# A change to a kernel

A Trainium2 kernel in raw Bass. Each change is traced through the code before it is run; then its result is given, and at the end why.

## The inputs

From the reference program:

~~~python
D_MODEL = 1024
BATCH = 1
SEQ = 256
DEPTH = 1
D_MIX = D_MODEL
D_POOL = D_MIX // 2
POOL_WINDOWS = (2, 4, 8, 16)
N_POOL_GROUPS = len(POOL_WINDOWS)
POOL_GROUP = D_POOL // N_POOL_GROUPS
D_ATTN = D_MIX - D_POOL
HEAD_DIM = 64
N_HEADS = D_ATTN // HEAD_DIM
DILATED_PATTERNS = ((128, 1), (512, 4), (2048, 16))
Q_BLOCK = 128
N_EXPERTS = 32
TOP_K = 4
D_EXPERT = D_MODEL
SWIGLU_LIMIT = 7.0
SWIGLU_ALPHA = 1.702
EPS = 1e-5
NEG_INF = -1e30
kernel_name = 'hybrid_pool_dilated_attn_moe'
_drawn_inputs = setup_inputs
def setup_inputs(seed: int = 0) -> dict:
    key = jax.random.key(seed)
    ks = jax.random.split(key, 14)
    f32 = jnp.float32
    d_in = D_POOL + 3 * D_ATTN
    nrm = lambda k, shape, scale: jax.random.normal(k, shape, f32) * scale
    return {
        'x': nrm(ks[0], (BATCH, SEQ, D_MODEL), 1.0),
        'g_mix': 1.0 + nrm(ks[1], (DEPTH, D_MODEL), 0.02),
        'w_in': nrm(ks[2], (DEPTH, D_MODEL, d_in), D_MODEL ** -0.5),
        'w_pool': nrm(ks[3], (DEPTH, N_POOL_GROUPS, POOL_GROUP, POOL_GROUP), POOL_GROUP ** -0.5),
        'pool_scale': 1.0 + nrm(ks[4], (DEPTH, D_POOL), 0.02),
        'w_out': nrm(ks[5], (DEPTH, D_MIX, D_MODEL), D_MIX ** -0.5),
        'g_ffn': 1.0 + nrm(ks[6], (DEPTH, D_MODEL), 0.02),
        'w_router': nrm(ks[7], (DEPTH, D_MODEL, N_EXPERTS), D_MODEL ** -0.5),
        'b_router': nrm(ks[8], (DEPTH, N_EXPERTS), 0.01),
        'w_gu': nrm(ks[9], (DEPTH, N_EXPERTS, D_MODEL, 2 * D_EXPERT), D_MODEL ** -0.5),
        'b_gu': nrm(ks[10], (DEPTH, N_EXPERTS, 2 * D_EXPERT), 0.01),
        'w_down': nrm(ks[11], (DEPTH, N_EXPERTS, D_EXPERT, D_MODEL), D_EXPERT ** -0.5),
        'b_down': nrm(ks[12], (DEPTH, N_EXPERTS, D_MODEL), 0.01),
        'g_final': 1.0 + nrm(ks[13], (D_MODEL,), 0.02),
    }
def setup_inputs(seed=0):
    import zlib
    import numpy as np
    out = dict(_drawn_inputs(seed))
    spreads = {}
    factors = {'b_gu': 8.0, 'b_down': 8.0, 'g_final': 2.745}
    for name, (base, spread) in spreads.items():
        noise = np.random.default_rng([zlib.crc32(name.encode()), seed]).standard_normal(out[name].shape)
        drawn = base * np.exp(spread * noise) if base else spread * noise
        out[name] = __import__('jax').numpy.asarray(drawn.astype(out[name].dtype))
    for name, factor in factors.items():
        out[name] = (out[name] * factor).astype(out[name].dtype)
    return out
~~~

## The kernel

This version passes the check below. Parts that the changes do not touch are left out, as marked.

~~~python
from contextlib import ExitStack
import concourse.bass as bass
import numpy as np
from concourse import mybir
F32 = mybir.dt.float32
F32R = mybir.dt.float32r
I32 = mybir.dt.int32
U32 = mybir.dt.uint32
ALU = mybir.AluOpType
ACT = mybir.ActivationFunctionType
AX = mybir.AxisListType
P = 128
T, D = 256, 1024
TT = T // P
DC = D // P
DP = 512
DA = 512
H, HD = 8, 64
WINDOWS = (2, 4, 8, 16)
PATTERNS = ((128, 1), (512, 4), (2048, 16))
E, K, FE = 32, 4, 1024
LIMIT, ALPHA, EPS = 7.0, 1.702, 1e-5
NEG = -1e30
SLOTS = 64
PAD = 16
# ... lines 26 to 32 stand in the diff
ITER_U = 2 * (GU_U + DN_U)
PRE_U = GU_U
PAIRS = E // 2
_AT, _n = {}, 0
for _name, _w in (("ident", P), ("earlier", P), ("ones", P), ("slots", SLOTS), ("experts", E),
# ... lines 38 to 41 left out
def constants():
# ... lines 43 to 48 left out
    put("earlier", r[:, None] < r[None, :])
    put("ones", np.ones((P, P)))
    put("slots", np.tile(np.arange(SLOTS) + 1, (P, 1)))
    put("experts", np.tile(np.arange(E), (P, 1)))
    put("limits", np.tile([SLOTS, 2 * SLOTS, 3 * SLOTS, T], (P, 1)))
    diff = np.arange(T)[:, None] - np.arange(T)[None, :]
# ... lines 55 to 60 left out
def hybrid_layer(nc, x, g_mix, w_in, w_pool, pool_scale, w_out, g_ffn, w_router, b_router,
                 w_gu, b_gu, w_down, b_down, g_final, consts, out):
    KB = 1024
    with ExitStack() as ctx:
        def sem(name):
            return ctx.enter_context(nc.semaphore(name))
# ... lines 67 to 69 left out
        def at(name, shape, dt, off):
            size = 4
            for s in shape[1:]:
                size *= s
            assert off + size <= arena_bytes, (name, off, size)
            return nc.alloc_sbuf_tensor_at(name, shape, dt, offset=base + off)
        W = PAD + T
        raw = at("raw", [P, RAW, 2, UW], F32, 0)
        acc = at("acc", [P, TT, D], F32, 160 * KB)
# ... lines 79 to 87 left out
        biasT = at("biasT", [P, 2 * DC, E], F32, 180 * KB)
        comb2 = at("comb2", [P, TT, P], F32, 182 * KB)
        h2 = at("h2", [P, TT, D], F32, 184 * KB)
        disp = at("disp", [P, TT, 2, SLOTS], F32, 192 * KB + 256)
        gated = at("gated", [P, TT, 2, 2, SLOTS], F32, 193 * KB + 256)
        gfin = at("gfin", [P, D], F32, 128 * KB)
        outs = at("outs", [P, TT, D], F32, 168 * KB)
        junk3 = [at(f"junk3{t}", [P, D], F32, (184 + 4 * t) * KB) for t in range(TT)]
        win = at("win", [P, 2, DC, HALF], F32, 0)
        winl = at("winl", [P, 2, DC, HALF], F32R, 0)
        winh = at("winh", [P, 2, DC, HALF], F32R, 64 * KB)
        wout = at("wout", [P, DC, D], F32, 128 * KB)
        woutl = at("woutl", [P, DC, D], F32R, 128 * KB)
# ... lines 101 to 116 stand in the diff
        qT = at("qT", [P, 4, T], F32, 188 * KB + 256)
        kT = at("kT", [P, 4, T], F32, 192 * KB + 256)
        vau = at("vau", [P, TT, H, HD + 1], F32, 197 * KB)
        prT = at("prT", [P, 3 * H, P], F32, 168 * KB)
        bgu = at("bgu", [E, 2 * FE], F32, 168 * KB)
        junk2 = [at(f"junk2{t}", [P, D], F32, (184 + 4 * t) * KB) for t in range(TT)]
        h2T = at("h2T", [P, DC, T], F32, 128 * KB)
        onehot = at("onehot", [P, TT, K, E], F32, 195 * KB + 256)
        weighted = at("weighted", [P, TT, K, E], F32, 183 * KB)
        top = [0]
        def small(name, shape, dt=F32):
            size = 4
            for s in shape[1:]:
# ... lines 130 to 132 left out
        top[0] = 197 * KB + 4 * TT * H * (HD + 1)
        cst = small("cst", [P, N_CONST])
        wrt = small("wrt", [P, DC, E])
        rsb = small("rsb", [P, T])
        brt = small("brt", [P, E])
        vecT = small("vecT", [P, 2 * DC + 4])
# ... lines 139 to 148 left out
        lg = small("lg", [P, TT, E])
# ... lines 150 to 157 left out
        mask = small("mask", [P, TT, E])
        comb = small("comb", [P, TT, E])
        ssqh = small("ssqh", [P, 2])
        rank = small("rank", [P, TT, E])
        most = small("most", [P, 1])
# ... lines 163 to 167 left out
        assert top[0] <= 197 * KB + 4 * TT * H * (HD + 1)
        ps = ctx.enter_context(nc.psum_tensor("ps", [P, 8, 512], F32))
# ... lines 170 to 172 left out
        def c_(name, rows=P):
            lo, hi = _AT[name]
            return cst[0:rows, lo:hi]
        def bc(ap, *dims):
            return ap.broadcast_to(list(dims))
        x_loaded = [sem(f"x_loaded{t}") for t in range(TT)]
# ... lines 179 to 185 stand in the diff
        gT_loaded, gfin_loaded = sem("gT_loaded"), sem("gfin_loaded")
        out_weighted, out_ready = sem("out_weighted"), [sem(f"out_ready{t}") for t in range(TT)]
        stored = sem("stored")
        squares, inv_ready, rstd_ready, scaled = sem("squares"), sem("inv_ready"), sem("rstd_ready"), sem("scaled")
        dve_step, pool_step = sem("dve_step"), sem("pool_step")
        vec_turned, vec_ready = sem("vec_turned"), sem("vec_ready")
        x_turned, hTh_ready, hTl_ready = sem("x_turned"), sem("hTh_ready"), sem("hTl_ready")
        win_high, win_low, ymix_dve = (
            [sem(f"win_high{h}") for h in range(2)], [sem(f"win_low{h}") for h in range(2)], sem("ymix_dve"))
        diag_ready, rsb_turned, rsb_ready = sem("diag_ready"), sem("rsb_turned"), sem("rsb_ready")
        q_summed, u_summed, k_summed = sem("q_summed"), sem("u_summed"), sem("k_summed")
        win_used, q_ready, k_ready, u_ready, v_ready = (
            sem("win_used"), sem("q_ready"), sem("k_ready"), sem("u_ready"), sem("v_ready"))
        windows_summed, means_ready = sem("windows_summed"), sem("means_ready")
        pads_ready, pooled_ready, ypool_done, ypool_high, ypool_ready = (
            sem("pads_ready"), sem("pooled_ready"), sem("ypool_done"), sem("ypool_high"), sem("ypool_ready"))
        scores, masked, max_ready, exp_done = sem("scores"), sem("masked"), sem("max_ready"), sem("exp_done")
        probs_turned, prT_act, prT_dve, attended, yat_ready, yat_turned, ymix_ready = (
            sem("probs_turned"), sem("prT_act"), sem("prT_dve"), sem("attended"), sem("yat_ready"),
            sem("yat_turned"), sem("ymix_ready"))
        half_added, wrt_scaled = sem("half_added"), sem("wrt_scaled")
        projected, h2_turned, h2T_act, h2T_dve, logits = (
            sem("projected"), sem("h2_turned"), sem("h2T_act"), sem("h2T_dve"), sem("logits"))
        top_ready, exp4_done, mask_ready, ranked, comb_ready, comb_turned = (
            sem("top_ready"), sem("exp4_done"), sem("mask_ready"), sem("ranked"), sem("comb_ready"),
            sem("comb_turned"))
        rounds_ready, ysc_zeroed, dispT_zeroed, comb2_zeroed = (
            sem("rounds_ready"), sem("ysc_zeroed"), sem("dispT_zeroed"), sem("comb2_zeroed"))
        unit_used = sem("unit_used")
        bias_turned, biasT_ready, bias_added = sem("bias_turned"), sem("biasT_ready"), sem("bias_added")
        gu_copied, outputs_ready = sem("gu_copied"), sem("outputs_ready")
        gu_turned, gate_clipped, up_clipped = sem("gu_turned"), sem("gate_clipped"), sem("up_clipped")
        sig_done, gsig_done, act_ready = sem("sig_done"), sem("gsig_done"), sem("act_ready")
        first_disp, disp_ready, gated_ready, gathered, xT_ready = (
            sem("first_disp"), sem("disp_ready"), sem("gated_ready"), sem("gathered"), sem("xT_ready"))
        pair_copied, disp_turned, dispT_ready = sem("pair_copied"), sem("disp_turned"), sem("dispT_ready")
        scattered, added, pair_taken = sem("scattered"), sem("added"), sem("pair_taken")
# ... lines 223 to 231 left out
        def _(sp):
            sp.dma_start(cst[:, 0:P], consts[:, 0:P]).then_inc(ident_loaded, 16)
            for t in range(TT):
                sp.dma_start(acc[:, t, :], x[0, t * P:(t + 1) * P, :]).then_inc(x_loaded[t], 16)
            for h in range(2):
                for c in range(DC):
                    sp.dma_start(win[:, h, c, :], w_in[0, c * P:(c + 1) * P, h * HALF:(h + 1) * HALF]).then_inc(
                        win_loaded[h][c], 16)
                    if h == 0 and c == 1:
                        sp.dma_start(cst[:, P:N_CONST], consts[:, P:N_CONST]).then_inc(const_loaded, 16)
            sp.dma_start(wrt[:], w_router[0].rearrange("(c p) e -> p c e", p=P)).then_inc(router_loaded, 16)
# ... lines 243 to 251 stand in the diff
                    src = w_gu[0, bass.ds(e, 1), 2 * first * P:2 * (first + 1) * P, :].rearrange(
                        "a (p r) n -> p (a r n)", r=2)
                else:
                    u = first - GU_U
                    src = w_down[0, bass.ds(e, 1), 4 * u * P:4 * (u + 1) * P, :].rearrange(
                        "a (p r) n -> p (a r n)", r=4)
                sp.dma_start(dst, src).then_inc(raw_loaded[s], 16)
            sp.wait_ge(u_summed, 1)
            sp.dma_start(wpool[:], w_pool[0].rearrange("g c d -> c g d")).then_inc(wpool_loaded, 16)
# ... lines 261 to 277 stand in the diff
            last_two = sp.snap(sp.value_load(further[0:1, 0:1], min_val=0, max_val=T // SLOTS - 1) * (PAIRS // 2) + (PAIRS // 2 - 1))
            def iteration(j, half, last):
                i = j * 2 + half
                a = pair_of(i) * 2
                nxt = pair_of(i + 1) * 2
                for k in range(EARLY, ITER_U + (0 if last else EARLY)):
# ... lines 284 to 286 left out
                    sp.wait_ge(unit_used, i * ITER_U + PRE_U + at_ - RAW + 1)
                    s = buffer(half, at_)
                    if k < GU_U + DN_U:
                        load(a, k, s)
                    elif k < 2 * GU_U + DN_U:
                        load(nxt, k - GU_U - DN_U, s)
                    elif k < ITER_U:
                        load(a + 1, k - GU_U - DN_U, s)
                    else:
                        load(nxt + 1, k - ITER_U, s)
            with sp.Fori(0, last_two) as j:
# ... lines 298 to 301 left out
            for t in (1, 0):
                sp.wait_ge(out_ready[t], 1)
                sp.dma_start(out[0, t * P:(t + 1) * P, :], outs[:, t, :]).then_inc(stored, 16)
            sp.wait_ge(stored, 16 * TT)
        @block.gpsimd
        def _(pool):
            steps = [0]
            def link(ins):
# ... lines 310 to 317 stand in the diff
            link(pool.tensor_tensor(wsA[:, :, 1:W], uT[:, :, 1:W], uT[:, :, 0:W - 1], ALU.add))
            link(pool.tensor_tensor(wsB[:, 1:4, 3:W], wsA[:, 1:4, 3:W], wsA[:, 1:4, 1:W - 2], ALU.add))
            link(pool.tensor_tensor(wsA[:, 2:4, 7:W], wsB[:, 2:4, 7:W], wsB[:, 2:4, 3:W - 4], ALU.add))
            pool.tensor_tensor(wsB[:, 3:4, 15:W], wsA[:, 3:4, 15:W], wsA[:, 3:4, 7:W - 8], ALU.add).then_inc(windows_summed, 1)
            pool.wait_ge(windows_summed, 1)
            for g, w in enumerate(WINDOWS):
                ins = pool.tensor_tensor(pooled[:, g, 0:PAD], (wsA, wsB)[g % 2][:, g, PAD:2 * PAD],
                                         c_("invcount")[:, g * PAD:(g + 1) * PAD], ALU.mult)
            link(ins)
            pool.wait_ge(means_ready, 1)
            pool.tensor_tensor(pooled[:], pooled[:], uT[:, :, PAD:W], ALU.subtract).then_inc(pooled_ready, 1)
            pool.wait_ge(attended, 2)
            pool.memset(ysc[:, 0, :], 0.0).then_inc(ysc_zeroed, 1)
            pool.wait_ge(projected, 3)
# ... lines 332 to 336 left out
            last_pair = pool.snap(pool.value_load(further[0:1, 0:1], min_val=0, max_val=T // SLOTS - 1) * PAIRS + (PAIRS - 1))
            pool.wait_ge(gfin_loaded, 16)
            pool.wait_ge(added, last_pair * 4 + 6 + TT)
            pool.tensor_tensor(outs[:, 0, :], acc[:, 0, :], gfin[:], ALU.mult).then_inc(out_weighted, 1)
        @block.scalar
        def _(act):
            act.dma_start(vecs[0:DC, :], g_mix.rearrange("a (c p) -> (a c) p", p=P)).then_inc(vec_loaded, 16)
            act.dma_start(vecs[DC:DC + 4, :], pool_scale.rearrange("a (c p) -> (a c) p", p=P)).then_inc(vec_loaded, 16)
            act.dma_start(vecs[DC + 4:2 * DC + 4, :], g_ffn.rearrange("a (c p) -> (a c) p", p=P)).then_inc(vec_loaded, 16)
            act.wait_ge(ident_loaded, 16)
            act.activation(scrap[:, 0:1], c_("ident")[:, 0:1], ACT.Sqrt)
            def win_part(h, c):
                act.wait_ge(win_loaded[h][c], 16)
                act.activation(winh[:, h, c, :], win[:, h, c, :], ACT.Copy).then_inc(win_high[h], 1)
            def turned_high(b):
                act.wait_ge(x_turned, b + 1)
                for c in (2 * b, 2 * b + 1):
                    ins = act.activation(hTh[:, c, :], ps[:, b, (c % 2) * T:(c % 2 + 1) * T], ACT.Copy,
                                         scale=vecT[:, c:c + 1])
# ... lines 356 to 365 left out
            for t in range(TT):
                act.wait_ge(x_loaded[t], 16)
                act.activation(junk[t][:], acc[:, t, :], ACT.Square, accum_out=ssq[:, t:t + 1]).then_inc(squares, 1)
# ... lines 369 to 374 left out
                win_part(1, c)
            act.activation(scrap[:, 1:2], c_("ident")[:, 0:1], ACT.Exp)
            act.wait_ge(q_summed, 1)
# ... lines 378 to 387 stand in the diff
                for s in range(H):
                    ins = act.activation(sm[:, s, :], sm[:, s, :], ACT.Exp, bias=nmx[:, tile, s:s + 1])
                ins.then_inc(exp_done, 1)
            act.wait_ge(windows_summed, 1)
# ... lines 392 to 399 stand in the diff
            act.activation(vau[:, 1, :, 0:HD], ps[:, 3, :].rearrange("p (h d) -> p h d", h=H), ACT.Copy,
                           scale=rs[:, 1:2]).then_inc(v_ready, 1)
            for n in (0, 2, 4):
                act.wait_ge(probs_turned, n + 1)
                act.activation(prT[:, 4 * n:4 * n + 4, :].rearrange("p a b -> p (a b)"), ps[:, 4 + n % 4, :],
                               ACT.Copy).then_inc(prT_act, 1)
# ... lines 406 to 418 stand in the diff
                act.wait_ge(inv_ready, t + 2)
                act.activation(rs[:, t:t + 1], inv[:, t:t + 1], ACT.Sqrt).then_inc(rstd_ready, 1)
                act.wait_ge(rstd_ready, t + 2)
                act.activation(h2[:, t, :], acc[:, t, :], ACT.Copy, scale=rs[:, t:t + 1]).then_inc(scaled, 1)
            def copy_turned(count, t, c, n, bank):
                act.wait_ge(h2_turned, count)
                act.activation(h2T[:, c:c + n, t * P:(t + 1) * P], ps[:, bank, 0:n * P].rearrange("p (c t) -> p c t", c=n),
                               ACT.Copy).then_inc(h2T_act, 1)
# ... lines 427 to 436 stand in the diff
            root(1)
            act.activation(scrap[:, 3:4], c_("ones")[:, 0:1], ACT.Exp)
            act.wait_ge(top_ready, 1)
# ... lines 440 to 442 left out
            act.activation(scrap[:, 4:5], c_("ident")[:, 0:1], ACT.Sigmoid)
            def gu_copy(e, half, used):
# ... lines 445 to 447 left out
                act.activation(gu[:], ps[:, GU[half]:GU[half] + 2, :].rearrange("p a b -> p (a b)"),
                               ACT.Copy).then_inc(gu_copied, 1)
# ... lines 450 to 452 left out
            def y_copy(i, half, used):
                act.wait_ge(unit_used, used)
                act.wait_ge(scattered, i * 4 + 4)
                act.activation(ysc[:, half, :], ps[:, Y[half], :], ACT.Copy).then_inc(outputs_ready, 1)
            gu_copy(0, 0, PRE_U)
            act.wait_ge(rounds_ready, 1)
            last_pair = act.snap(act.value_load(further[0:1, 0:1], min_val=0, max_val=T // SLOTS - 1) * PAIRS + (PAIRS - 1))
# ... lines 460 to 462 left out
            def iteration(i, last):
# ... lines 464 to 470 left out
                else:
                    act.activation(scrap[:, 5:6], c_("ones")[:, 0:1], ACT.Sqrt)
                    act.wait_ge(unit_used, used(i, ITER_U - GU_U))
                    act.activation(ysc[0:SLOTS, 1, :], ps[0:SLOTS, Y[1], :], ACT.Copy).then_inc(outputs_ready, 1)
# ... lines 475 to 477 left out
            for t in range(TT):
                act.wait_ge(added, last_pair * 4 + 6 + TT + 2 * t)
                act.activation(junk3[t][:], acc[:, t, :], ACT.Square, accum_out=ssq[:, t:t + 1]).then_inc(squares, 1)
# ... lines 481 to 485 left out
            act.activation(outs[:, 0, :], outs[:, 0, :], ACT.Copy, scale=rs[:, 0:1]).then_inc(out_ready[0], 1)
        @block.vector
        def _(dve):
            steps = [0]
            def link(ins):
                steps[0] += 1
                ins.then_inc(dve_step, 1)
                dve.wait_ge(dve_step, steps[0])
            dve.wait_ge(vec_turned, 1)
            dve.tensor_copy(vecT[:], ps[:, 7, 0:2 * DC + 4]).then_inc(vec_ready, 1)
            dve.wait_ge(vec_ready, 1)
            def win_rest(h, c):
                dve.wait_ge(win_high[h], c + 1)
                dve.tensor_tensor(winl[:, h, c, :], win[:, h, c, :], winh[:, h, c, :].bitcast(F32),
                                  ALU.subtract).then_inc(win_low[h], 1)
            def turned_low(b):
                dve.wait_ge(hTh_ready, b + 1)
                for c in (2 * b, 2 * b + 1):
                    ins = dve.scalar_tensor_tensor(
                        out=hTl[:, c, :], in0=ps[:, b, (c % 2) * T:(c % 2 + 1) * T], scalar=vecT[:, c:c + 1],
                        in1=hTh[:, c, :].bitcast(F32), op0=ALU.mult, op1=ALU.subtract)
# ... lines 507 to 515 left out
            dve.wait_ge(squares, 2)
            link(dve.tensor_scalar(inv[:], ssq[:], 1.0 / D, EPS, ALU.mult, ALU.add))
# ... lines 518 to 521 left out
            dve.tensor_scalar(rsq[:], rs[:], HD ** -0.5, None, ALU.mult)
            for t in range(TT):
                ins = dve.tensor_scalar(diag[:, t, :], c_("ident"), rs[:, t:t + 1], None, ALU.mult)
            ins.then_inc(diag_ready, 1)
            for c in range(DC):
                win_rest(1, c)
                if c == 4:
                    dve.wait_ge(rsb_turned, 1)
                    dve.tensor_copy(rsb[:], ps[:, 2, 0:T]).then_inc(rsb_ready, 1)
            def by_rstd(out_, bank):
                return dve.tensor_tensor(out_, ps[:, bank:bank + 2, :].rearrange("p a (b t) -> p (a b) t", b=2),
                                         bc(rsb[:].rearrange("p (a t) -> p a t", a=1), P, 4, T), ALU.mult)
            dve.wait_ge(rsb_ready, 1)
            dve.wait_ge(u_summed, 1)
            by_rstd(uT[:, :, PAD:W], 4).then_inc(u_ready, 1)
            def wout_rest(c):
# ... lines 538 to 548 stand in the diff
                dve.scalar_tensor_tensor(
                    out=sm[:], in0=ps[:, bank:bank + H * keys // 512, :].rearrange("p a (b k) -> p (a b) k", k=keys),
                    scalar=rsq[:, 1 - n:2 - n], in1=bc(c_(lncount).rearrange("p (a k) -> p a k", a=1), P, H, keys),
                    op0=ALU.mult, op1=ALU.add).then_inc(masked, 1)
                dve.wait_ge(masked, n + 1)
                link(dve.tensor_reduce(mxs[:, n, :], sm[:], AX.X, ALU.max))
                dve.tensor_scalar(nmx[:, n, :], mxs[:, n, :], -1.0, None, ALU.mult).then_inc(max_ready, 1)
            dve.wait_ge(const_loaded, 16)
# ... lines 557 to 559 left out
            dve.tensor_scalar(vau[:, 0, :, 0:HD], ps[:, 2, :].rearrange("p (h d) -> p h d", h=H), rs[:, 0:1], None,
                              ALU.mult).then_inc(v_ready, 1)
            for n in (1, 3, 5):
                dve.wait_ge(probs_turned, n + 1)
                dve.tensor_copy(prT[:, 4 * n:4 * n + 4, :].rearrange("p a b -> p (a b)"),
                                ps[:, 4 + n % 4, :]).then_inc(prT_dve, 1)
# ... lines 566 to 573 stand in the diff
                o = ps[:, 6 - 2 * n:8 - 2 * n, 0:4 * (HD + 1)].rearrange("p a (h d) -> p a h d", d=HD + 1)
                link(dve.reciprocal(rden[:, n, :].rearrange("p (a h) -> p a h", a=2), o[:, :, :, HD]))
                for half in range(2):
                    r = rden[:, n, 4 * half:4 * half + 4].rearrange("p (h a) -> p h a", a=1)
                    ins = dve.tensor_tensor(
                        yat[:, 1 - n, half * 256:half * 256 + 256].rearrange("p (h d) -> p h d", d=HD),
                        o[:, half, :, 0:HD], bc(r, P, 4, HD), ALU.mult)
# ... lines 581 to 588 stand in the diff
                dve.wait_ge(projected, count)
                return dve.tensor_tensor(acc[:, t, lo * 512:hi * 512],
                                         ps[:, 2 * t + lo:2 * t + hi, :].rearrange("p a b -> p (a b)"),
                                         acc[:, t, lo * 512:hi * 512], ALU.add)
            def copy_turned(count, t, c, n, bank):
                dve.wait_ge(h2_turned, count)
                dve.tensor_copy(h2T[:, c:c + n, t * P:(t + 1) * P],
                                ps[:, bank, 0:n * P].rearrange("p (c t) -> p c t", c=n)).then_inc(h2T_dve, 1)
            def inverse_tile(t, count):
                dve.wait_ge(squares, count + 1)
                link(dve.tensor_scalar(inv[:, t:t + 1], ssq[:, t:t + 1], 1.0 / D, EPS, ALU.mult, ALU.add))
                dve.reciprocal(inv[:, t:t + 1], inv[:, t:t + 1]).then_inc(inv_ready, 1)
            def top(t):
                dve.wait_ge(logits, t + 1)
                dve.wait_ge(rstd_ready, t + 2)
                link(dve.scalar_tensor_tensor(out=lg[:, t, :], in0=ps[:, t, 0:E], scalar=rs[:, t:t + 1],
                                              in1=brt[:], op0=ALU.mult, op1=ALU.add))
                link(dve.max(v8[:, t, :], lg[:, t, :]))
                link(dve.max_index(i8[:, t, :], v8[:, t, :], lg[:, t, :]))
                link(dve.tensor_copy(i4[:, t, :], i8[:, t, 0:K]))
                link(dve.tensor_tensor(onehot[:, t], bc(c_("experts").rearrange("p (a e) -> p a e", a=1), P, K, E),
                                       bc(i4[:, t, :].rearrange("p (k a) -> p k a", a=1), P, K, E), ALU.is_equal))
                dve.tensor_reduce(mask[:, t, :], onehot[:, t].rearrange("p k e -> p e k"), AX.X,
                                  ALU.add).then_inc(mask_ready, 1)
            def first_slots(t, counts):
                dve.wait_ge(ranked, t + 1)
                dve.wait_ge(mask_ready, t + 1)
                link(dve.scalar_tensor_tensor(out=rank[:, t, :], in0=counts, scalar=1.0, in1=mask[:, t, :],
                                              op0=ALU.add, op1=ALU.mult))
                return dve.tensor_tensor(disp[:, t, :, :],
                                         bc(c_("slots").rearrange("p (a s) -> p a s", a=1), P, 2, SLOTS),
                                         bc(rank[:, t, 0:2].rearrange("p (a b) -> p a b", b=1), P, 2, SLOTS), ALU.is_equal)
            def gather_copy(job, count):
                dve.wait_ge(gathered, count)
                dve.tensor_tensor(xT[:, 4 * job:4 * job + 4].rearrange("p c e s -> p c (e s)"),
                                  ps[:, M[job], :].rearrange("p (c s) -> p c s", c=4),
                                  bc(gT[:, 4 * job:4 * job + 4].rearrange("p (c a) -> p c a", a=1), P, 4, P),
                                  ALU.mult).then_inc(xT_ready, 1)
            dve.wait_ge(router_loaded, 32)
            dve.wait_ge(gT_loaded, 16)
            for c in range(DC):
# ... lines 630 to 639 stand in the diff
            dve.wait_ge(squares, 5)
            link(dve.tensor_tensor(ssq[:, 1:2], ssqh[:, 0:1], ssqh[:, 1:2], ALU.add))
            inverse_tile(1, 4)
            top(1)
            dve.tensor_scalar(nv1[:], v8[:, :, 0], -1.0, None, ALU.mult).then_inc(top_ready, 1)
            first_slots(1, ps[:, 3, 0:E]).then_inc(disp_ready, 1)
            dve.wait_ge(exp4_done, 2)
            link(dve.reciprocal(r4[:], s4[:]))
# ... lines 648 to 654 stand in the diff
            link(dve.tensor_tensor(weighted[:].rearrange("p t k e -> p (t k) e"),
                                   onehot[:].rearrange("p t k e -> p (t k) e"),
                                   bc(g4[:].rearrange("p t (k a) -> p (t k) a", a=1), P, TT * K, E), ALU.mult))
            link(dve.tensor_reduce(comb[:], weighted[:].rearrange("p t k e -> p t e k"), AX.X, ALU.add))
            dve.wait_ge(comb2_zeroed, 1)
            for h in range(2):
                ins = dve.tensor_copy(comb2[:, :, h * SLOTS:h * SLOTS + E], comb[:])
# ... lines 662 to 665 left out
            def build_gated(count):
                dve.wait_ge(pair_copied, count)
                for t in range(TT):
                    for a in range(2):
                        ins = dve.tensor_scalar(gated[:, t, a, :, :],
                                                bc(c_("slots").rearrange("p (a s) -> p a s", a=1), P, 2, SLOTS),
                                                rpair[:, t, a:a + 1], cpair[:, t, a:a + 1], ALU.is_equal, ALU.mult)
                ins.then_inc(gated_ready, 1)
            def build_disp(e):
                for t in range(TT):
                    mine = rank[:, t, bass.ds(e, 2)].rearrange("p (a b) -> p a b", b=1)
                    ins = dve.tensor_tensor(disp[:, t, :, :],
                                            bc(c_("slots").rearrange("p (a s) -> p a s", a=1), P, 2, SLOTS),
# ... lines 679 to 693 left out
            dve.tensor_copy(dispT[:, 0, :, :], ps[:, 4, 0:T].rearrange("p (t q) -> p t q", t=TT)).then_inc(outputs_ready, 1)
# ... lines 695 to 702 left out
            def swiglu(e, half):
                dve.wait_ge(sig_done, e + 1)
                dve.tensor_tensor(sig[:], gate[:], sig[:], ALU.mult).then_inc(gsig_done, 1)
                dve.wait_ge(gsig_done, e + 1)
                dve.scalar_tensor_tensor(out=actT[:, half], in0=lin[:], scalar=1.0, in1=sig[:], op0=ALU.add,
                                         op1=ALU.mult).then_inc(act_ready, 1)
# ... lines 709 to 752 left out
            dve.tensor_scalar(outs[:, 1, :], outs[:, 1, :], rs[:, 1:2], None, ALU.mult).then_inc(out_ready[1], 1)
        @block.tensor
        def _(pe):
            def mm(out_, lhsT, rhs, start=True, stop=True, shared=False):
                return pe.matmul(out_, lhsT, rhs, start=start, stop=stop, skip_group_check=shared)
            pe.wait_ge(ident_loaded, 16)
            for _ in range(8):
                mm(ps[:, 4, 0:P], c_("ident"), c_("ident"))
            pe.wait_ge(vec_loaded, 48)
            pe.transpose(ps[:, 7, 0:2 * DC + 4], vecs[:], c_("ident", 2 * DC + 4)[:, 0:2 * DC + 4]).then_inc(vec_turned, 1)
# ... lines 763 to 770 left out
            def by_channel(c, bank, h, column):
                first, last = c == 0, c == DC - 1
                for j in range(4):
                    o = ps[:, bank + j // 2, (j % 2) * T:(j % 2 + 1) * T]
                    cols = slice(column + j * P, column + (j + 1) * P)
# ... lines 776 to 779 left out
            def by_token(c, h, column):
                first, last = c == 0, c == DC - 1
                for t in range(TT):
                    o, cols, tok = ps[:, 2 + t, :], slice(column, column + DA), slice(t * P, (t + 1) * P)
# ... lines 784 to 788 left out
            for c in range(DC):
# ... lines 790 to 793 left out
                if c == 5:
                    pe.wait_ge(const_loaded, 16)
                    pe.wait_ge(diag_ready, 1)
                    for t in range(TT):
                        ins = mm(ps[:, 2, t * P:(t + 1) * P], c_("ones"), diag[:, t, :])
                    ins.then_inc(rsb_turned, 1)
# ... lines 800 to 805 left out
            def score(n, bank, keys):
                tile = 1 - n
                for h in range(H):
                    s = (h % 2) * 4 + h // 2
                    rows = slice((h % 2) * HD, (h % 2 + 1) * HD)
                    per = 512 // keys
                    ins = mm(ps[:, bank + s // per, (s % per) * keys:(s % per + 1) * keys],
# ... lines 813 to 815 left out
            for c in range(DC):
# ... lines 817 to 821 left out
                    score(1, 0, P)
                v = by_token(c, 1, DA)
            v.then_inc(win_used, 1)
# ... lines 825 to 833 stand in the diff
                    src = sm0[:, 4 * (n - 4) + j, :] if n >= 4 else sm1[:, 2 * n + j // 2, (j % 2) * P:(j % 2 + 1) * P]
                    ins = pe.transpose(ps[:, 4 + n % 4, j * P:(j + 1) * P], src, c_("ident"))
                ins.then_inc(probs_turned, 1)
# ... lines 837 to 842 left out
            for g in range(4):
                ins = mm(ps[:, g // 2, (g % 2) * T:(g % 2 + 1) * T], wpool[:, g, :], pooled[:, g, :])
            ins.then_inc(ypool_done, 1)
# ... lines 846 to 850 left out
            def attend(tile, bank):
                for h in range(H):
                    s = (h % 2) * 4 + h // 2
                    out_ = ps[:, bank + h // 4, (h % 4) * (HD + 1):(h % 4 + 1) * (HD + 1)]
                    for kb in range(tile + 1):
                        src = 2 * s + kb if tile else 2 * H + s
                        ins = mm(out_, prT[:, src, :], vau[:, kb, h, :], start=kb == 0, stop=kb == tile)
                ins.then_inc(attended, 1)
            pe.wait_ge(prT_act, 2)
            pe.wait_ge(prT_dve, 2)
            pe.wait_ge(pads_ready, 2)
# ... lines 862 to 868 left out
            project(0, 0, range(4))
            project(0, 1, range(4))
            pe.wait_ge(yat_ready, 2)
            for j in range(4):
                for t in range(TT):
                    ins = pe.transpose(ps[:, 6 + j // 2, (j % 2) * T + t * P:(j % 2) * T + (t + 1) * P],
# ... lines 875 to 885 stand in the diff
                return ins
            def route(t, chunks):
                for c in chunks:
                    ins = mm(ps[:, t, 0:E], h2T[:, c, t * P:(t + 1) * P], wrt[:, c, :], start=c == 0, stop=c == DC - 1)
                return ins
            def first_gather(t, job):
                for c in range(4 * job, 4 * job + 4):
                    ins = mm(ps[:, M[job], (c % 4) * P:(c % 4 + 1) * P],
                             h2[:, t, :].rearrange("p (k q r) -> p k r q", q=P, r=2)[:, c // 2, c % 2, :],
                             disp[:, t, :, :], start=t == 0 and c % 4 == 0, stop=t == TT - 1, shared=True)
                return ins
# ... lines 897 to 929 stand in the diff
            first_gather(1, 1).then_inc(gathered, 1)
            def gather(job):
                for c in range(4 * job, 4 * job + 4):
                    for t in range(TT):
                        ins = mm(ps[:, M[job], (c % 4) * P:(c % 4 + 1) * P],
# ... lines 935 to 937 left out
            def gu_unit(half, c, s, value):
# ... lines 939 to 941 left out
                for b in range(2):
                    for h in range(2):
                        col = h * FE + b * 512
                        ins = mm(ps[h * SLOTS:(h + 1) * SLOTS, GU[half] + b, :], xT[:, c, half, :],
                                 raw[:, PLACE[s], r, col:col + 512], start=c == 0, stop=c == DC - 1)
                if r == 1:
                    ins.then_inc(unit_used, 1)
            def down_unit(half, u, s, value):
                pe.wait_ge(raw_loaded[s], value)
                for r in range(4):
                    m = 4 * u + r
                    for h in range(2):
                        col = r % 2 * D + h * 512
                        ins = mm(ps[h * SLOTS:(h + 1) * SLOTS, Y[half], :], actT[:, half, m, :],
                                 raw[:, PLACE[s], r // 2, col:col + 512], start=m == 0, stop=m == DC - 1)
                ins.then_inc(unit_used, 1)
            def turn_gu(e):
                pe.wait_ge(gu_copied, e + 1)
                for m in range(DC):
                    ins = pe.transpose(ps[:, M[m // 4], (m % 4) * P:(m % 4 + 1) * P],
                                       gu[:].rearrange("p (u q r) -> p u r q", q=P, r=4)[:, m // 4, m % 4, :], c_("ident"))
# ... lines 963 to 976 left out
            pe.wait_ge(bgu_loaded, 16)
# ... lines 978 to 1067 left out
~~~

## The check

Each version is built for the chip and then run in the instruction-level simulator with its race detector on. The run must end, and the outputs must be finite and agree with the reference within bounds. A version can fail by a data race, a semaphore race, a deadlock, NaN or inf, wrong values, a read of memory that it has not written, or a refusal by the build. The simulator fills memory that was never written with NaN and refuses most reads of bytes that still belong to an earlier tile.

## Change 1, to the kernel above

~~~diff
--- before.py
+++ after.py
@@ -26,7 +26,7 @@
 N_IN = DP + 3 * DA
 UW = 2048
 RAW = 8
-PLACE = (2, 3, 6, 7, 4, 5, 0, 1)
+PLACE = (2, 3, 6, 7, 0, 1, 4, 5)
 HALF = N_IN // 2
 GU_U, DN_U = 4, 2
 EARLY = RAW - GU_U
@@ -101,16 +101,16 @@
         wouth = at("wouth", [P, DC, D], F32R, 64 * KB)
         hTh = at("hTh", [P, DC, T], F32R, 168 * KB)
         hTl = at("hTl", [P, DC, T], F32R, 176 * KB)
-        junk = [at(f"junk{t}", [P, D], F32, (128 + 4 * t) * KB) for t in range(TT)]
-        diag = at("diag", [P, TT, P], F32, 136 * KB)
-        vecs = at("vecs", [2 * DC + 4, P], F32, 137 * KB)
+        junk = [at(f"junk{t}", [P, D], F32, (188 + 4 * t) * KB + 256) for t in range(TT)]
+        diag = at("diag", [P, TT, P], F32, 184 * KB)
+        vecs = at("vecs", [2 * DC + 4, P], F32, 196 * KB + 256)
         pooled = at("pooled", [P, 4, T], F32, 4 * KB)
-        mixh = at("mixh", [P, DC, T], F32R, 0)
-        mixl = at("mixl", [P, DC, T], F32R, 8 * KB)
+        mixh = [at("mixh0", [P, DC // 2, T], F32R, 184 * KB), at("mixh1", [P, DC // 2, T], F32R, 168 * KB)]
+        mixl = [at("mixl0", [P, DC // 2, T], F32R, 188 * KB), at("mixl1", [P, DC // 2, T], F32R, 172 * KB)]
         wsA = at("wsA", [P, 4, W], F32, 8 * KB)
         wsB = at("wsB", [P, 4, W], F32, 8 * KB + 16 * W)
         sm1 = at("sm1", [P, H, 2 * P], F32, 16 * KB + 512)
-        yat = at("yat", [P, TT, DA], F32, 16 * KB + 512)
+        yat = at("yat", [P, TT, DA], F32, 180 * KB)
         sm0 = at("sm0", [P, H, P], F32, 24 * KB + 512)
         wpool = at("wpool", [P, 4, P], F32, 28 * KB + 512)
         uT = at("uT", [P, 4, W], F32, 184 * KB)
@@ -179,7 +179,8 @@
         raw_loaded = [sem(f"raw_loaded{s}") for s in range(RAW)]
         win_loaded = [[sem(f"win_loaded{h}{c}") for c in range(DC)] for h in range(2)]
         ident_loaded, const_loaded, vec_loaded, wout_loaded = (
-            sem("ident_loaded"), sem("const_loaded"), sem("vec_loaded"), sem("wout_loaded"))
+            sem("ident_loaded"), sem("const_loaded"), sem("vec_loaded"),
+            [sem(f"wout_loaded{b}") for b in range(DC // 2)])
         wpool_loaded, router_loaded = sem("wpool_loaded"), sem("router_loaded")
         wout_high, wout_low, half_projected = sem("wout_high"), sem("wout_low"), sem("half_projected")
         bgu_loaded, bdown_loaded = sem("bgu_loaded"), sem("bdown_loaded")
@@ -243,9 +244,9 @@
             sp.dma_start(brt[:], b_router.broadcast_to([P, E])).then_inc(router_loaded, 16)
             sp.dma_start(gT[:].rearrange("p (k r) -> p k r", r=2),
                          g_ffn.rearrange("a (k p r) -> p (a k) r", p=P, r=2)).then_inc(gT_loaded, 16)
-            sp.wait_ge(rsb_turned, 1)
-            sp.wait_ge(squares, 2)
-            sp.dma_start(wout[:], w_out[0].rearrange("(c p) n -> p c n", p=P)).then_inc(wout_loaded, 16)
+            for b in range(DC // 2):
+                sp.dma_start(wout[:, 2 * b:2 * b + 2, :], w_out[0, 2 * b * P:2 * (b + 1) * P, :].rearrange(
+                    "(c p) n -> p c n", p=P)).then_inc(wout_loaded[b], 16)
             def load(e, first, s):
                 dst = raw[:, PLACE[s]].rearrange("p r n -> p (r n)")
                 if first < GU_U:
@@ -261,17 +262,18 @@
             sp.wait_ge(win_used, 1)
             for c in range(GU_U):
                 load(0, c, c)
-            sp.wait_ge(attended, 2)
-            sp.dma_start(bgu[:], b_gu[0]).then_inc(bgu_loaded, 16)
+            sp.wait_ge(ypool_done, 1)
+            load(1, 0, 4)
+            sp.wait_ge(probs_turned, 6)
+            load(1, 1, 5)
             sp.wait_ge(ysc_zeroed, 1)
             for h in range(2):
                 sp.dma_start(ysc[h * SLOTS:h * SLOTS + E, 0, :], b_down[0, :, h * 512:(h + 1) * 512]).then_inc(bdown_loaded, 16)
             sp.wait_ge(half_projected, 1)
-            load(1, 0, 4)
+            load(1, 2, 6)
             sp.wait_ge(projected, 3)
-            load(1, 1, 5)
-            load(1, 2, 6)
             load(1, 3, 7)
+            sp.dma_start(bgu[:], b_gu[0]).then_inc(bgu_loaded, 16)
             sp.wait_ge(logits, 2)
             sp.dma_start(gfin[:], g_final.rearrange("(a n) -> a n", a=1).broadcast_to([P, D])).then_inc(gfin_loaded, 16)
             sp.wait_ge(rounds_ready, 1)
@@ -310,8 +312,9 @@
                 steps[0] += 1
                 ins.then_inc(pool_step, 1)
                 pool.wait_ge(pool_step, steps[0])
+            pool.memset(vau[:, :, :, HD:HD + 1], 1.0).then_inc(pads_ready, 1)
+            pool.wait_ge(rsb_turned, 1)
             pool.memset(uT[:, :, 0:PAD], 0.0).then_inc(pads_ready, 1)
-            pool.memset(vau[:, :, :, HD:HD + 1], 1.0).then_inc(pads_ready, 1)
             pool.wait_ge(const_loaded, 16)
             pool.wait_ge(u_ready, 1)
             pool.wait_ge(pads_ready, 2)
@@ -378,10 +381,11 @@
             act.activation(qT[:].rearrange("p c t -> p (c t)"), ps[:, 6:8, :].rearrange("p a b -> p (a b)"),
                            ACT.Copy).then_inc(q_ready, 1)
             def wout_part(c):
+                if c % 2 == 0:
+                    act.wait_ge(wout_loaded[c // 2], 16)
                 act.activation(wouth[:, c, :], wout[:, c, :], ACT.Copy).then_inc(wout_high, 1)
             act.wait_ge(u_summed, 1)
-            act.wait_ge(wout_loaded, 16)
-            for c in range(4):
+            for c in range(DC):
                 wout_part(c)
             def exps(tile, sm):
                 act.wait_ge(max_ready, tile + 1)
@@ -392,8 +396,6 @@
             for g, w in enumerate(WINDOWS):
                 ins = act.activation(pooled[:, g, PAD:T], (wsA, wsB)[g % 2][:, g, 2 * PAD:W], ACT.Copy, scale=1.0 / w)
             ins.then_inc(means_ready, 1)
-            for c in range(4, DC):
-                wout_part(c)
             exps(0, sm1)
             exps(1, sm0)
             act.wait_ge(win_used, 1)
@@ -406,13 +408,13 @@
                 if n == 2:
                     act.wait_ge(ypool_done, 1)
                     for g in range(4):
-                        ins = act.activation(mixh[:, g, :], ps[:, g // 2, (g % 2) * T:(g % 2 + 1) * T], ACT.Copy,
+                        ins = act.activation(mixh[0][:, g, :], ps[:, g // 2, (g % 2) * T:(g % 2 + 1) * T], ACT.Copy,
                                              scale=vecT[:, DC + g:DC + g + 1])
                         if g % 2:
                             ins.then_inc(ypool_high, 1)
             act.wait_ge(yat_turned, 1)
             for b in range(2):
-                act.activation(mixh[:, 4 + 2 * b:6 + 2 * b, :].rearrange("p a b -> p (a b)"), ps[:, 6 + b, :],
+                act.activation(mixh[1][:, 2 * b:2 * b + 2, :].rearrange("p a b -> p (a b)"), ps[:, 6 + b, :],
                                ACT.Copy).then_inc(ymix_ready, 1)
             act.activation(scrap[:, 2:3], c_("ident")[:, 0:1], ACT.Sqrt)
             def root(t):
@@ -427,10 +429,10 @@
             act.wait_ge(added, 1)
             act.activation(junk2[0][:], acc[:, 0, :], ACT.Square, accum_out=ssq[:, 0:1]).then_inc(squares, 1)
             copy_turned(1, 0, 0, 4, 4)
+            root(0)
             act.wait_ge(half_added, 1)
             act.activation(junk2[1][:, 0:512], acc[:, 1, 0:512], ACT.Square, accum_out=ssqh[:, 0:1]).then_inc(squares, 1)
             copy_turned(3, 1, 0, 4, 6)
-            root(0)
             act.wait_ge(added, 2)
             act.activation(junk2[1][:, 512:D], acc[:, 1, 512:D], ACT.Square, accum_out=ssqh[:, 1:2]).then_inc(squares, 1)
             copy_turned(4, 1, 4, 2, 7)
@@ -538,11 +540,11 @@
                 dve.wait_ge(wout_high, c + 1)
                 dve.tensor_tensor(woutl[:, c, :], wout[:, c, :], wouth[:, c, :].bitcast(F32),
                                   ALU.subtract).then_inc(wout_low, 1)
-            for c in range(5):
+            for c in range(6):
                 wout_rest(c)
             dve.wait_ge(k_summed, 1)
             by_rstd(kT[:], 0).then_inc(k_ready, 1)
-            for c in range(5, DC):
+            for c in range(6, DC):
                 wout_rest(c)
             def mask_and_max(n, sm, bank, lncount, keys):
                 dve.wait_ge(scores, n + 1)
@@ -566,8 +568,8 @@
             for g in range(4):
                 dve.wait_ge(ypool_high, g // 2 + 1)
                 ins = dve.scalar_tensor_tensor(
-                    out=mixl[:, g, :], in0=ps[:, g // 2, (g % 2) * T:(g % 2 + 1) * T], scalar=vecT[:, DC + g:DC + g + 1],
-                    in1=mixh[:, g, :].bitcast(F32), op0=ALU.mult, op1=ALU.subtract)
+                    out=mixl[0][:, g, :], in0=ps[:, g // 2, (g % 2) * T:(g % 2 + 1) * T], scalar=vecT[:, DC + g:DC + g + 1],
+                    in1=mixh[0][:, g, :].bitcast(F32), op0=ALU.mult, op1=ALU.subtract)
             ins.then_inc(ypool_ready, 1)
             for n in range(2):
                 dve.wait_ge(attended, n + 1)
@@ -581,8 +583,8 @@
                 ins.then_inc(yat_ready, 1)
             for b in range(2):
                 dve.wait_ge(ymix_ready, b + 1)
-                ins = dve.tensor_tensor(mixl[:, 4 + 2 * b:6 + 2 * b, :].rearrange("p a b -> p (a b)"), ps[:, 6 + b, :],
-                                        mixh[:, 4 + 2 * b:6 + 2 * b, :].rearrange("p a b -> p (a b)").bitcast(F32),
+                ins = dve.tensor_tensor(mixl[1][:, 2 * b:2 * b + 2, :].rearrange("p a b -> p (a b)"), ps[:, 6 + b, :],
+                                        mixh[1][:, 2 * b:2 * b + 2, :].rearrange("p a b -> p (a b)").bitcast(F32),
                                         ALU.subtract)
             ins.then_inc(ymix_dve, 1)
             def add_mixer(t, lo, hi, count):
@@ -630,10 +632,10 @@
                 ins = dve.tensor_scalar(wrt[:, c, :], wrt[:, c, :], vecT[:, DC + 4 + c:DC + 5 + c], None, ALU.mult)
             ins.then_inc(wrt_scaled, 1)
             add_mixer(0, 0, 2, 1).then_inc(added, 1)
-            add_mixer(1, 0, 1, 2).then_inc(half_added, 1)
             copy_turned(2, 0, 4, 4, 5)
             inverse_tile(0, 2)
             top(0)
+            add_mixer(1, 0, 1, 2).then_inc(half_added, 1)
             add_mixer(1, 1, 2, 3).then_inc(added, 1)
             first_slots(0, ps[:, 5, 0:E]).then_inc(first_disp, 1)
             copy_turned(4, 1, 6, 2, 4)
@@ -648,7 +650,8 @@
             link(dve.tensor_tensor(g4[:], e4[:], bc(r4[:].rearrange("p (t a) -> p t a", a=1), P, TT, K), ALU.mult))
             gather_copy(0, 1)
             gather_copy(1, 2)
-            link(dve.tensor_reduce(most[:], ps[:, 3, E:2 * E], AX.X, ALU.max))
+            dve.wait_ge(ranked, 3)
+            link(dve.tensor_reduce(most[:], ps[:, 5, 0:E], AX.X, ALU.max))
             link(dve.tensor_scalar(over[:], c_("limits"), most[:, 0:1], None, ALU.is_lt))
             link(dve.tensor_reduce(nover[:], over[:], AX.X, ALU.add))
             dve.tensor_copy(further[:], nover[:]).then_inc(rounds_ready, 1)
@@ -825,9 +828,10 @@
             def project(t, n, chunks):
                 tok, cols, o = slice(t * P, (t + 1) * P), slice(n * 512, (n + 1) * 512), ps[:, 2 * t + n, :]
                 for c in chunks:
-                    mm(o, mixh[:, c, tok], wouth[:, c, cols], start=c == 0, stop=False)
-                    mm(o, mixh[:, c, tok], woutl[:, c, cols], start=False, stop=False)
-                    ins = mm(o, mixl[:, c, tok], wouth[:, c, cols], start=False, stop=c == DC - 1)
+                    high, low = mixh[c // 4][:, c % 4, tok], mixl[c // 4][:, c % 4, tok]
+                    mm(o, high, wouth[:, c, cols], start=c == 0, stop=False)
+                    mm(o, high, woutl[:, c, cols], start=False, stop=False)
+                    ins = mm(o, low, wouth[:, c, cols], start=False, stop=c == DC - 1)
                 return ins
             def turn_probs(n):
                 for j in range(4):
@@ -875,11 +879,10 @@
                                        yat[:, t, j * P:(j + 1) * P], c_("ident"))
             ins.then_inc(yat_turned, 1)
             project(1, 0, range(4))
-            project(1, 1, range(4)).then_inc(half_projected, 1)
             pe.wait_ge(ymix_dve, 1)
             project(0, 0, range(4, DC))
             project(0, 1, range(4, DC)).then_inc(projected, 1)
-            project(1, 0, range(4, DC)).then_inc(projected, 1)
+            project(1, 1, range(4)).then_inc(half_projected, 1)
             def turn_chunks(t, chunks, bank):
                 for n, c in enumerate(chunks):
                     ins = pe.transpose(ps[:, bank, n * P:(n + 1) * P], acc[:, t, c * P:(c + 1) * P], c_("ident"))
@@ -897,33 +900,35 @@
             pe.wait_ge(added, 1)
             turn_chunks(0, range(4), 4).then_inc(h2_turned, 1)
             turn_chunks(0, range(4, DC), 5).then_inc(h2_turned, 1)
-            project(1, 1, range(4, 6))
-            pe.wait_ge(half_added, 1)
-            turn_chunks(1, range(4), 6).then_inc(h2_turned, 1)
+            project(1, 0, range(4, 6))
             pe.wait_ge(wrt_scaled, 1)
             pe.wait_ge(h2T_act, 1)
             pe.wait_ge(h2T_dve, 1)
             route(0, range(DC)).then_inc(logits, 1)
+            project(1, 0, range(6, DC)).then_inc(projected, 1)
+            project(1, 1, range(4, 6))
+            pe.wait_ge(half_added, 1)
+            turn_chunks(1, range(4), 6).then_inc(h2_turned, 1)
             project(1, 1, range(6, DC)).then_inc(projected, 1)
             pe.wait_ge(mask_ready, 1)
             mm(ps[:, 5, 0:E], c_("earlier"), mask[:, 0, :]).then_inc(ranked, 1)
             pe.wait_ge(h2T_act, 2)
+            route(1, range(4))
             pe.wait_ge(added, 2)
             turn_chunks(1, (4, 5), 7)
             turn_chunks(1, (6, 7), 4).then_inc(h2_turned, 1)
-            route(1, range(4))
             pe.wait_ge(h2T_act, 3)
             pe.wait_ge(h2T_dve, 2)
             route(1, range(4, DC)).then_inc(logits, 1)
+            mm(ps[:, 3, 0:E], c_("ones"), mask[:, 0, :], stop=False, shared=True)
             pe.wait_ge(first_disp, 1)
             pe.wait_ge(scaled, 1)
             first_gather(0, 0)
             first_gather(0, 1)
             pe.wait_ge(mask_ready, 2)
-            mm(ps[:, 3, 0:E], c_("earlier"), mask[:, 1, :], stop=False, shared=True)
-            mm(ps[:, 3, 0:E], c_("ones"), mask[:, 0, :], start=False, stop=False, shared=True)
-            mm(ps[:, 3, E:2 * E], c_("ones"), mask[:, 0, :], start=False, stop=False, shared=True)
-            mm(ps[:, 3, E:2 * E], c_("ones"), mask[:, 1, :], start=False, shared=True).then_inc(ranked, 1)
+            mm(ps[:, 3, 0:E], c_("earlier"), mask[:, 1, :], start=False, shared=True).then_inc(ranked, 1)
+            mm(ps[:, 5, 0:E], c_("ones"), mask[:, 0, :], stop=False)
+            mm(ps[:, 5, 0:E], c_("ones"), mask[:, 1, :], start=False).then_inc(ranked, 1)
             pe.wait_ge(disp_ready, 1)
             pe.wait_ge(scaled, 2)
             first_gather(1, 0).then_inc(gathered, 1)
~~~

### Trace

1. The hunks, in order.
- `PLACE` becomes (2,3,6,7,0,1,4,5). One place of `raw` is 2·2048·4 = 16 KB.
- `junk`, `diag`, `vecs`, `yat` move; `mixh` and `mixl` become two halves each.
- `wout_loaded` becomes four semaphores. `wout` loads in four DMAs, and the waits on `rsb_turned` and `squares` go.
- SP: the loads of expert 1 get new waits; `bgu` moves behind `projected` 3.
- Pool: the `uT` pad memset waits for `rsb_turned`.
- ACT: all eight `wout_part` run early, `mixh` is renamed, `root(0)` moves up.
- DVE: `wout_rest` splits 6/2, `mixl` is renamed, `add_mixer(1, 0, 1, 2)` moves down, `most` reads bank 5 after `ranked` 3.
- PE: `project`, `route`, `turn_chunks` are reordered; ranking uses banks 3 and 5; `ranked` gains a third increment.

2. Address map, in KB.
- `junk` 188.25 to 196.25, `diag` 184 to 185, `vecs` 196.25 to 196.75.
- `mixh0` 184 to 188, `mixl0` 188 to 192, `mixh1` 168 to 172, `mixl1` 172 to 176, `yat` 180 to 184.
- Neighbours: `uT` is 4·272·4 = 4352 B, 184 to 188.25; `qT` 188.25 to 192.25; `kT` 192.25 to 196.25; `vau` from 197; `prT` 168 to 180; `bgu` 168 to 176; `hTh`/`hTl` 168 to 184.
- Slots s = 4, 5, 6, 7 now land at 0 to 16, 16 to 32, 64 to 80, 80 to 96.

3. The early `wout` DMA into 128 to 160. The removed waits protected `junk`, `diag` and `vecs`, which have left that range. Each `wout_loaded[b]` belongs to one DMA; c = 0, 2, 4, 6 wait for 16 on b = 0..3. `wouth` (64 to 96) overwrites `winh` half 0 behind `act.wait_ge(u_summed, 1)`, which now precedes all eight chunks. `wout_rest(c)` keeps `dve.wait_ge(wout_high, c + 1)`.

4. Does `junk`, `diag` or `vecs` collide with the later owner? `qT` is written on ACT after `q_summed`. `rsb_turned` sits at c == 5 of the first PE loop and depends on `diag_ready`, hence on `squares` 2, so both junk writes are complete. `kT` is written on DVE after `dve.wait_ge(squares, 2)`. `diag` shares 184 to 185 with `uT`: the pad memset waits `rsb_turned`, the DVE write waits `rsb_ready`. `pads_ready` still reaches 2. `vecs` touches neither `kT` (ends 196.25) nor `vau`.

5. `load(1, 0, 4)` into 0 to 16 after `ypool_done`. The range holds `pooled` (4 to 8), read by the matmuls that raise `ypool_done`, and `wsA`/`wsB` (8 KB to 16896 B), read before `means_ready` and `pooled_ready`. The PE wait on `pooled_ready` is left out. `win` half 0 is closed by the earlier `sp.wait_ge(win_used, 1)`.

6. `load(1, 1, 5)` into 16 to 32 after `probs_turned` 6. `sm1` and `sm0` are last read by the six transposes, `wpool` by `ypool_done`, which SP has already waited for. `yat` has left the range. No reader remains.

7. `load(1, 2, 6)` into 64 to 80, `wouth` chunks 0 to 3. The last reader is `project(1, 1, range(4))`, which carries `half_projected`; the Trainium skill, TensorE: Matmul & The Clock Gate, states that matmuls start and end in program order. `load(1, 3, 7)` covers chunks 4 to 7 and waits `projected` 3, still the final `project(1, 1, range(6, DC))`. The `bgu` DMA over `mixh1`/`mixl1` follows that same wait.

8. The mix buffers. `mixh0` overwrites `uT` after `ypool_done`, downstream of the Pool subtract. `mixl0` overwrites `qT` after `probs_turned` 6, downstream of both score passes. `mixh1`/`mixl1` overwrite `prT` after `yat_turned`, which follows `yat_ready` 2 and `attended` 2. `yat` overwrites `hTl` after `attended`, later on PE than `win_used`.

9. Are `mixh0`/`mixl0` dead before their successors write? `junk2[0]` and `h2[:, 0]` occupy 184 to 188, `junk2[1]` and `h2[:, 1]` 188 to 192. PE now issues:
`project(0, 1, range(4, DC)).then_inc(projected, 1)`, then `project(1, 1, range(4)).then_inc(half_projected, 1)`.
The second call runs c = 0..3, so `high` is `mixh[0][:, c, 128:256]` and `low` is `mixl[0][...]`: twelve matmuls of 512 columns reading 184 to 192.

10. The writer of 184 to 188. ACT runs `act.wait_ge(added, 1)` and then `act.activation(junk2[0][:], acc[:, 0, :], ACT.Square, ...)`. `added` 1 comes from `add_mixer(0, 0, 2, 1)`, which waits `projected` 1. That increment precedes `project(1, 1, range(4))`. Earlier ACT waits (`yat_turned`) are older still, and only SP waits on `half_projected` in the printed lines. The first ACT wait that covers the call is `h2_turned` 1 in `copy_turned`, which comes after the Square. So the Square writes all of 184 to 188 while nothing orders it against PE's reads of `mixh0`. This is a data race on every schedule, and if the write lands first bank 3 also gets squares as weights.

11. The other successors. `h2[:, 0]` in `root(0)` follows `copy_turned(1, ...)`, whose `h2_turned` 1 comes after the call on PE. `junk2[1]` waits `half_added`, hence `projected` 2. Both are ordered.

12. Cycles in the reorder? DVE `top(0)` needs `logits` 1 and `rstd_ready` 2. `route(0)` needs `h2T_act` 1, `h2T_dve` 1 and `wrt_scaled`; `root(0)` needs `inv_ready` 2 from `inverse_tile(0, 2)`, which needs `squares` 3. None of these needs `half_added`. After `route(0)` PE raises `projected` 2, DVE raises `half_added`, PE turns into bank 6 and raises `projected` 3. No cycle appears.

13. PSUM groups. `route(0)` writes bank 0 after `added` 1; the open groups are in banks 2 and 3. `route(1, range(4))` writes bank 1, read by `add_mixer(0, ...)` before `added` 1. The new start in bank 3 follows `pe.wait_ge(added, 2)`. `first_slots(1)` waits `ranked` 2 for bank 3. The bank 5 total follows `first_disp` 1, so the read in `first_slots(0)` is complete, and `most` waits `ranked` 3. Whether `M` includes bank 5 is left out; the `most` read there is not judged.

14. Weighing. Steps 3 to 8 and 11 to 13 close on printed waits, apart from the noted omissions. Step 10 is an unordered write of `junk2[0]` against PE reads of `mixh0`, a missing edge independent of timing. The race detector should report it at the Square or at the matmuls of `project(1, 1, range(4))`, before any wrong value reaches the output. The forecast is a data race.

Verdict before the run: it fails with a data race (chance of passing: 4 in 100).

### Result

The version failed with a data race.

~~~text
RaceCondition: Single-core race (core 0)
WRITE(junk20_98) without proper synchronization with prior op READ(mixh0_82) which is PE instruction #501, but this WRITE is only synchronized with PE instructions through #499.
Prior Instruction I-1801 :  PE Matmult out=[dt.float32@ps_set+1536:[[4096, 128], [1, 512]]] in=[dt.float32r@woutl_73_set+512:[[8192, 128], [1, 512]], dt.float32r@mixh0_82_set+128:[[1024, 128], [1, 128]]] start_tensor_calc=False stop_tensor_calc=False tile_size=(128, 128) tile_position=(0, 0) 
Current Instruction I-675 : ACT Activation wait:S[added]>=1 out=[dt.float32@junk20_98_set:[[1024, 128], [1, 1024]], dt.float32@ssq_108_set:[[2, 128], [1, 1]]] in=[dt.float32@acc_50_set:[[2048, 128], [1, 1024]], 0, 1, 0] func=ActivationFunctionType.Square  update:S[squares]++1
~~~

## Trying a fix

Step 10 found it: the Square writing `junk20_98` (I-675) waits only for `added` 1, which covers PE through #499, while #501 (I-1801) reads `mixh0_82`. ACT needs `half_projected` 1; waiting there keeps the new PE order.

~~~diff
--- before.py
+++ after.py
@@ -428,4 +428,5 @@
                                ACT.Copy).then_inc(h2T_act, 1)
             act.wait_ge(added, 1)
+            act.wait_ge(half_projected, 1)
             act.activation(junk2[0][:], acc[:, 0, :], ACT.Square, accum_out=ssq[:, 0:1]).then_inc(squares, 1)
             copy_turned(1, 0, 0, 4, 4)
~~~

`half_projected` rises on the last matmul of `project(1, 1, range(4))`, so every read of `mixh0` ends before the Square writes. PE reaches that call after `projected` 1 without a printed wait, so no cycle arises; the count stays 1 for both waiters. The remaining risk is a fault that the race hid, such as the reuse of bank 5 beside `M`, or the new `raw` places against buffers in left-out lines. Chance of passing: 85 in 100.

The patched version passed the check.

The run confirms that no further fault was hidden from this check; it does not show the numbers on a chip, where the patched version was not run. The patch cures the fault with the order it needs and keeps the new PE order. It gives up the overlap of tile 0's Square with `project(1, 1, range(4))`. Moving `junk2[0]` off `mixh0` would likely serve too, though left-out buffers bear on where.

## Why change 1 failed

Engines are ordered only by semaphores, as the Trainium skill, Trainium Architecture — The Big Picture, states, and an increment covers nothing that its engine issues after it. Before the change the mix buffers lay at 0 to 16 KB, so `junk2` overlapped no operand of `project`. The call `project(1, 1, range(4))` also stood before the increment of `projected` 1, so the wait on `added` 1 covered it. The fault takes both hunks, the moved buffers and the moved call. A chip is exposed too; an early Square would feed squares into bank 3 (not run).

The trace in hindsight. Step 10 decided it, on the range from step 9. Step 6 miscounts: `probs_turned` 6 covers six groups of four transposes, 24 in all; its ordering holds. Steps 3, 4, 5 and 8 rested partly on left-out PE lines (the increments of `u_summed` and `q_summed`, the wait on `pooled_ready`, the score passes), and step 13 left `M` unjudged; the patched version keeps those lines and the detector raised nothing there. Step 11 closed `h2[:, 0]` by `h2_turned` 1; in the patched version the earlier wait on `half_projected` already covers that write, so no run tests that closure alone.

To carry over. When matmuls are moved behind a semaphore increment, or their operand is moved onto bytes that a later buffer reuses, follow the wait chain of each engine's first write to that buffer back to the PE increment and check that the last read of the operand precedes or carries it. Discarded outputs such as `junk2` count as writers.
